# Latent projection moved from strided token chunks to contiguous token classes, with the rotary key part re-laid through DRAM

A Trainium2 kernel in Tile, reviewed for correctness before it was run.

## The reference

~~~python
import jax
import jax.numpy as jnp
from jax import lax
import numpy as np
D_MODEL = 1024
BATCH = 1
SEQ = 512
DEPTH = 2
CONV_WIDTH = 512
CONV_GROUPS = 8
CONV_K = 3
MLA_HEADS = 8
MLA_Q_LORA = 256
MLA_KV_LORA = 128
MLA_NOPE = 64
MLA_ROPE = 32
MLA_V = 64
MLA_QK = MLA_NOPE + MLA_ROPE
ROPE_THETA = 10000.0
DIL_PATTERNS = ((128, 1), (512, 4), (2048, 16))
DIL_GROUPS = len(DIL_PATTERNS)
DIL_HEADS = 8
DIL_HEAD_DIM = 64
DIL_WIDTH = DIL_HEADS * DIL_HEAD_DIM
N_BRANCH = 3
Q_BLOCK = 128
EPS = 1e-6
SPLIT_SIZES = ((CONV_WIDTH,) * 4
               + (MLA_Q_LORA, MLA_KV_LORA, MLA_ROPE, MLA_HEADS * MLA_V)
               + (DIL_GROUPS * DIL_WIDTH,) * 3 + (DIL_WIDTH,)
               + (N_BRANCH * D_MODEL,))
SPLIT_POINTS = tuple(int(v) for v in np.cumsum(SPLIT_SIZES)[:-1])
N_IN = int(sum(SPLIT_SIZES))
kernel_name = 'hybrid_gatedconv_mla_dilated_layer'
def rmsnorm(x, g):
    xf = x.astype(jnp.float32)
    y = xf * lax.rsqrt(jnp.mean(xf * xf, axis=-1, keepdims=True) + EPS)
    return (y * g.astype(jnp.float32)).astype(x.dtype)
def rope_tables(S):
    inv = ROPE_THETA ** (-jnp.arange(0, MLA_ROPE, 2, dtype=jnp.float32) / MLA_ROPE)
    ang = jnp.arange(S, dtype=jnp.float32)[:, None] * inv[None, :]
    return jnp.cos(ang), jnp.sin(ang)
def apply_rope(t, cos, sin):
    tf = t.astype(jnp.float32)
    t1, t2 = jnp.split(tf, 2, axis=-1)
    c = cos[None, :, None, :]
    s = sin[None, :, None, :]
    return jnp.concatenate([t1 * c - t2 * s, t2 * c + t1 * s], axis=-1).astype(t.dtype)
def alibi_slopes():
    n = DIL_GROUPS * DIL_HEADS
    m = 2.0 ** (-8.0 * jnp.arange(1, n + 1, dtype=jnp.float32) / n)
    return m.reshape(DIL_GROUPS, DIL_HEADS)
def causal_block_attention(q, k, v, scale):
    B, H, S, Dk = q.shape
    Dv = v.shape[-1]
    nqb = S // Q_BLOCK
    qb = q.reshape(B, H, nqb, Q_BLOCK, Dk).transpose(2, 0, 1, 3, 4)
    kf = k.astype(jnp.float32)
    vf = v.astype(jnp.float32)
    kpos = jnp.arange(S)
    def one_block(args):
        qblk, i = args
        s = jnp.einsum('bhqc,bhkc->bhqk', qblk.astype(jnp.float32), kf) * scale
        qpos = i * Q_BLOCK + jnp.arange(Q_BLOCK)
        s = jnp.where(kpos[None, :] <= qpos[:, None], s, -jnp.inf)
        p = jax.nn.softmax(s, axis=-1)
        return jnp.einsum('bhqk,bhkc->bhqc', p, vf)
    o = lax.map(one_block, (qb, jnp.arange(nqb)))
    return o.transpose(1, 2, 0, 3, 4).reshape(B, H, S, Dv)
def dilated_group_attention(q, k, v, slopes, dilation, n_back):
    B, S, H, hd = q.shape
    L = S // dilation
    nb = -(-L // Q_BLOCK)
    Lp = nb * Q_BLOCK
    def to_sub(t):
        return t.reshape(B, L, dilation, H, hd).transpose(0, 2, 3, 1, 4)
    qs = jnp.pad(to_sub(q).astype(jnp.float32), ((0, 0), (0, 0), (0, 0), (0, Lp - L), (0, 0)))
    qs = qs.reshape(B, dilation, H, nb, Q_BLOCK, hd)
    def windows(t):
        tp = jnp.pad(to_sub(t).astype(jnp.float32), ((0, 0), (0, 0), (0, 0), (Q_BLOCK, Lp - L), (0, 0)))
        tb = tp.reshape(B, dilation, H, nb + 1, Q_BLOCK, hd)
        return jnp.concatenate([tb[:, :, :, :-1], tb[:, :, :, 1:]], axis=4)
    kw = windows(k)
    vw = windows(v)
    qq = jnp.arange(Q_BLOCK)[:, None]
    kk = jnp.arange(2 * Q_BLOCK)[None, :]
    j = Q_BLOCK + qq - kk
    key_idx = (jnp.arange(nb)[:, None, None] - 1) * Q_BLOCK + kk[None]
    valid = (j >= 0) & (j <= n_back) & (key_idx >= 0)
    dist = (dilation * j).astype(jnp.float32)
    bias = -slopes.reshape(1, 1, H, 1, 1, 1) * dist
    scale = DIL_HEAD_DIM ** -0.5
    s = jnp.einsum('bdhnqc,bdhnkc->bdhnqk', qs, kw) * scale + bias
    s = jnp.where(valid, s, -jnp.inf)
    lse = jax.nn.logsumexp(s, axis=-1)
    p = jnp.exp(s - lse[..., None])
    o = jnp.einsum('bdhnqk,bdhnkc->bdhnqc', p, vw)
    o = o.reshape(B, dilation, H, Lp, hd)[:, :, :, :L]
    lse = lse.reshape(B, dilation, H, Lp)[:, :, :, :L]
    o = o.transpose(0, 3, 1, 2, 4).reshape(B, S, H, hd)
    lse = lse.transpose(0, 3, 1, 2).reshape(B, S, H)
    return o, lse
def hybrid_layer(x, norm_g, w_in, b_gate, conv_w, conv_b, q_a_norm_g, w_uq, kv_a_norm_g, w_ukv,
                 mla_q_norm_g, mla_k_norm_g, dil_q_norm_g, dil_k_norm_g,
                 w_out_a, w_out_b, w_out_c, w_o, cos, sin, slopes):
    B, S, _ = x.shape
    h = rmsnorm(x, norm_g)
    proj = h @ w_in
    (a_b, a_c, a_x, a_z, c_q, c_kv, k_pe, b_z, dq, dk, dv, c_z, gate_pre) = jnp.split(proj, SPLIT_POINTS, axis=-1)
    u = a_c * a_x
    up = jnp.pad(u, ((0, 0), (CONV_K - 1, 0), (0, 0)))
    conv = conv_b
    for tap in range(CONV_K):
        conv = conv + up[:, tap:tap + S] * conv_w[tap]
    y_a = a_b * conv * jax.nn.silu(a_z)
    q = (rmsnorm(c_q, q_a_norm_g) @ w_uq).reshape(B, S, MLA_HEADS, MLA_QK)
    kv = (rmsnorm(c_kv, kv_a_norm_g) @ w_ukv).reshape(B, S, MLA_HEADS, MLA_NOPE + MLA_V)
    k_nope, v = jnp.split(kv, [MLA_NOPE], axis=-1)
    k = jnp.concatenate([k_nope, jnp.broadcast_to(k_pe[:, :, None, :], (B, S, MLA_HEADS, MLA_ROPE))], axis=-1)
    q = rmsnorm(q, mla_q_norm_g)
    k = rmsnorm(k, mla_k_norm_g)
    q = jnp.concatenate([q[..., :MLA_NOPE], apply_rope(q[..., MLA_NOPE:], cos, sin)], axis=-1)
    k = jnp.concatenate([k[..., :MLA_NOPE], apply_rope(k[..., MLA_NOPE:], cos, sin)], axis=-1)
    o_b = causal_block_attention(q.transpose(0, 2, 1, 3), k.transpose(0, 2, 1, 3), v.transpose(0, 2, 1, 3),
                                 MLA_QK ** -0.5)
    o_b = o_b.transpose(0, 2, 1, 3).reshape(B, S, MLA_HEADS * MLA_V).astype(x.dtype)
    y_b = o_b * jax.nn.silu(b_z)
    dq = rmsnorm(dq.reshape(B, S, DIL_GROUPS, DIL_HEADS, DIL_HEAD_DIM), dil_q_norm_g[:, None, :])
    dk = rmsnorm(dk.reshape(B, S, DIL_GROUPS, DIL_HEADS, DIL_HEAD_DIM), dil_k_norm_g[:, None, :])
    dv = dv.reshape(B, S, DIL_GROUPS, DIL_HEADS, DIL_HEAD_DIM)
    outs = []
    lses = []
    for gi, (window, dilation) in enumerate(DIL_PATTERNS):
        o_g, lse_g = dilated_group_attention(dq[:, :, gi], dk[:, :, gi], dv[:, :, gi], slopes[gi],
                                             dilation, window // dilation)
        outs.append(o_g)
        lses.append(lse_g)
    alpha = jax.nn.softmax(jnp.stack(lses, axis=0), axis=0)
    o_c = jnp.sum(alpha[..., None] * jnp.stack(outs, axis=0), axis=0)
    o_c = o_c.reshape(B, S, DIL_WIDTH).astype(x.dtype)
    y_c = o_c * jax.nn.silu(c_z)
    g_a, g_b, g_c = jnp.split(jax.nn.sigmoid(gate_pre + b_gate), N_BRANCH, axis=-1)
    merged = g_a * (y_a @ w_out_a) + g_b * (y_b @ w_out_b) + g_c * (y_c @ w_out_c)
    return x + merged @ w_o
def setup_inputs(seed: int = 0) -> dict:
    key = jax.random.key(seed)
    ks = jax.random.split(key, 18)
    f32 = jnp.float32
    def nrm(k, shape, scale):
        return jax.random.normal(k, shape, f32) * scale
    def gain(k, shape):
        return 1.0 + 0.02 * jax.random.normal(k, shape, f32)
    Ld = DEPTH
    return {
        'x': jax.random.normal(ks[0], (BATCH, SEQ, D_MODEL), f32),
        'norm_g': gain(ks[1], (Ld, D_MODEL)),
        'w_in': nrm(ks[2], (Ld, D_MODEL, N_IN), D_MODEL ** -0.5),
        'b_gate': nrm(ks[3], (Ld, N_BRANCH * D_MODEL), 0.1),
        'conv_w': nrm(ks[4], (Ld, CONV_K, CONV_WIDTH), CONV_K ** -0.5),
        'conv_b': nrm(ks[5], (Ld, CONV_WIDTH), 0.02),
        'q_a_norm_g': gain(ks[6], (Ld, MLA_Q_LORA)),
        'w_uq': nrm(ks[7], (Ld, MLA_Q_LORA, MLA_HEADS * MLA_QK), MLA_Q_LORA ** -0.5),
        'kv_a_norm_g': gain(ks[8], (Ld, MLA_KV_LORA)),
        'w_ukv': nrm(ks[9], (Ld, MLA_KV_LORA, MLA_HEADS * (MLA_NOPE + MLA_V)), MLA_KV_LORA ** -0.5),
        'mla_q_norm_g': gain(ks[10], (Ld, MLA_QK)),
        'mla_k_norm_g': gain(ks[11], (Ld, MLA_QK)),
        'dil_q_norm_g': gain(ks[12], (Ld, DIL_GROUPS, DIL_HEAD_DIM)),
        'dil_k_norm_g': gain(ks[13], (Ld, DIL_GROUPS, DIL_HEAD_DIM)),
        'w_out_a': nrm(ks[14], (Ld, CONV_WIDTH, D_MODEL), CONV_WIDTH ** -0.5),
        'w_out_b': nrm(ks[15], (Ld, MLA_HEADS * MLA_V, D_MODEL), (MLA_HEADS * MLA_V) ** -0.5),
        'w_out_c': nrm(ks[16], (Ld, DIL_WIDTH, D_MODEL), DIL_WIDTH ** -0.5),
        'w_o': nrm(ks[17], (Ld, D_MODEL, D_MODEL), D_MODEL ** -0.5),
    }
def reference(x, norm_g, w_in, b_gate, conv_w, conv_b, q_a_norm_g, w_uq, kv_a_norm_g, w_ukv,
              mla_q_norm_g, mla_k_norm_g, dil_q_norm_g, dil_k_norm_g, w_out_a, w_out_b, w_out_c, w_o):
    cos, sin = rope_tables(x.shape[1])
    slopes = alibi_slopes()
    for l in range(DEPTH):
        x = hybrid_layer(x, norm_g[l], w_in[l], b_gate[l], conv_w[l], conv_b[l], q_a_norm_g[l], w_uq[l],
                         kv_a_norm_g[l], w_ukv[l], mla_q_norm_g[l], mla_k_norm_g[l], dil_q_norm_g[l],
                         dil_k_norm_g[l], w_out_a[l], w_out_b[l], w_out_c[l], w_o[l], cos, sin, slopes)
    return x
_drawn_inputs = setup_inputs
def setup_inputs(seed=0):
    import zlib
    import numpy as np
    out = dict(_drawn_inputs(seed))
    spreads = {}
    factors = {'norm_g': 2.786,
     'b_gate': 3.067,
     'conv_b': 5.87,
     'q_a_norm_g': 8.0,
     'kv_a_norm_g': 8.0,
     'mla_q_norm_g': 8.0,
     'mla_k_norm_g': 8.0,
     'dil_q_norm_g': 8.0,
     'dil_k_norm_g': 8.0}
    for name, (base, spread) in spreads.items():
        noise = np.random.default_rng([zlib.crc32(name.encode()), seed]).standard_normal(out[name].shape)
        drawn = base * np.exp(spread * noise) if base else spread * noise
        out[name] = jnp.asarray(drawn.astype(out[name].dtype))
    for name, factor in factors.items():
        out[name] = (out[name] * factor).astype(out[name].dtype)
    return out
~~~

## The kernel before

This version passed the check below.

Parts that the change does not touch are left out, as marked.

~~~python
from contextlib import ExitStack
import concourse.bass as bass
import concourse.tile as tile
from concourse import mybir
from concourse._compat import with_exitstack
F32 = mybir.dt.float32
F32R = mybir.dt.float32r
I32 = mybir.dt.int32
AF = mybir.ActivationFunctionType
ALU = mybir.AluOpType
AX = mybir.AxisListType
P = 128
S = 512
D = 1024
KD = D // P
NCH = S // P
DEPTH = 2
N_IN = 11168
EPS = 1e-6
MLA_SCALE = 96 ** -0.5
FAR = 1e30
HIGHEST = 3e38
W_AHEAD = 250
C8, C2, W_RAW, W_BUF = 2, 38, 5, 5
F_LORA, F_P1, F_P2, F_MLA, F_TAIL, N_TAIL = 24, 6, 10, 1.2, 5.0, 28
NV_POOL, N_WAKE = 1, 11
LAG, PV_LAG, T_LAG = 2, 2, 20
P1_AT, P2_AT = (0, 8, 16), (6, 14, 22)
L_STEPS = ((5, 7, 8), (2, 4, 8))
DIL_A, DIL_GAP, DIL_B, DIL_C = 8, 38, 3, 2
C_AB, C_AC, C_AX, C_AZ = 0, 512, 1024, 1536
C_LORA, W_LORA = 2048, 416
C_BZ, C_DIL, C_CZ, C_GATE = 2464, 2976, 7584, 8096
O_NORM, O_BG, O_CW, O_CB = 0, 8, 32, 44
O_QA, O_KVA, O_MQ, O_MK, O_DQ, O_DK, N_PRM = 48, 50, 51, 52, 53, 56, 59
@with_exitstack
def hybrid_kernel(ctx: ExitStack, tc: tile.TileContext, a: dict):
    nc = tc.nc
    cp = ctx.enter_context(tc.tile_pool(name="cp", bufs=1))
    hp = ctx.enter_context(tc.tile_pool(name="hp", bufs=1))
    wp = ctx.enter_context(tc.tile_pool(name="wp", bufs=4))
    sp = ctx.enter_context(tc.tile_pool(name="sp", bufs=2))
    dp = ctx.enter_context(tc.tile_pool(name="dp", bufs=2, space=bass.MemoryType.DRAM))
    pp = ctx.enter_context(tc.tile_pool(name="pp", bufs=2, space=bass.MemoryType.PSUM))
    ctx.enter_context(tc.manual_schedule(engines={mybir.EngineType.PE}))
    uid = [0]
    wlast = [None]
    def nm(s):
        uid[0] += 1
        return f"{s}_{uid[0]}"
    def psum(tag):
        return pp.tile([P, 512], F32, tag=tag, name=nm(tag), bufs=1 if tag in ("pv", "p1") else 2)
    def t8(shape, dt=F32):
        return sp.tile(shape, dt, tag="c8", name=nm("c8"), bufs=C8)
    def t2(shape, dt=F32):
        return sp.tile(shape, dt, tag="c2", name=nm("c2"), bufs=C2)
    def small(shape, tag, bufs=2):
        return sp.tile(shape, F32, tag=tag, name=nm(tag), bufs=bufs)
    ident = cp.tile([P, P], F32, name="ident")
    mask = cp.tile([P, S], F32, name="mask")
    cos2 = cp.tile([P, NCH, 32], F32, name="cos2")
    sin2 = cp.tile([P, NCH, 32], F32, name="sin2")
    ones = cp.tile([P, 1], F32, name="ones")
    nc.vector.memset(ones, 1.0)
    def load_constants():
        nc.sync.dma_start(ident, a["ident"])
        nc.sync.dma_start(mask, a["mask"])
        nc.sync.dma_start(cos2, a["cos2"])
        nc.sync.dma_start(sin2, a["sin2"])
    hhi = hp.tile([P, KD, S], F32R, name="hhi")
    hlo = hp.tile([P, KD, S], F32R, name="hlo")
    def rsqrt(y, v, shape):
        sh = sp.tile(shape, I32, tag="rs_i", name=nm("rs_i"), bufs=3)
        t = sp.tile(shape, F32, tag="rs_t", name=nm("rs_t"), bufs=3)
# ... lines 75 to 80 left out
    def split_weights(n, dmas, parts=1):
        with tc.high_priority(offset=max(0, min(W_AHEAD, tc.cur_priority - base[0]))):
            raw = wp.tile([P, 1024], F32, tag="wraw", name=nm("wraw"), bufs=W_RAW)
            for lo_, hi_, view, src in dmas:
                wlast[0] = nc.sync.dma_start(view(raw[:, lo_:hi_]), src)
            hi = wp.tile([P, 1024], F32R, tag="whi", name=nm("whi"), bufs=W_BUF)
            lo = wp.tile([P, 1024], F32R, tag="wlo", name=nm("wlo"), bufs=W_BUF)
            for i in range(parts):
                c = slice(i * n // parts, (i + 1) * n // parts)
                nc.scalar.copy(hi[:, c], raw[:, c])
                nc.vector.tensor_sub(lo[:, c], raw[:, c], hi[:, c])
        return hi, lo
    def mm3(out, lhs, rhs, start, stop):
        nc.tensor.matmul(out, lhs[0], rhs[0], start=start, stop=False)
        nc.tensor.matmul(out, lhs[0], rhs[1], start=False, stop=False)
        nc.tensor.matmul(out, lhs[1], rhs[0], start=False, stop=stop)
    def after_weights(dma):
        tc.add_manual_dep(dma.ins, wlast[0].ins.name,
                          mybir.DependencyInfo(mybir.DependencyClass.NoSync, mybir.DependencyReason.DATA),
                          reason="not before it is needed")
    def proj_t(wsrc, box, X=None):
        hi, lo = split_weights(1024, [(0, 1024, lambda t: t.rearrange("p (k n) -> p k n", k=KD), wsrc)])
        ps = psum("pj")
        for k in range(KD):
            cs = slice(k * P, (k + 1) * P)
            rhs = (X["hi"][k], X["lo"][k]) if X else (hhi[:, k], hlo[:, k])
            mm3(ps, (hi[:, cs], lo[:, cs]), rhs, k == 0, k == KD - 1)
            yield
        box.append(ps)
    def proj_n(wq, width, evac):
        for c in range(NCH):
            ps = psum("pj")
            for k in range(KD):
                hi, lo = wq[k // 2]
                cs = slice((k % 2) * width, (k % 2 + 1) * width)
                mm3(ps[:, :width], (of_class(hhi[:, k], c), of_class(hlo[:, k], c)), (hi[:, cs], lo[:, cs]), k == 0, k == KD - 1)
                if k == KD - 1:
                    evac(c, ps)
                yield
    def drain(g):
        for _ in g:
            pass
    def advance(g, n):
        for _ in range(n):
            if next(g, "end") == "end":
                return
    def tok_nat(c):
        return slice(c * P, (c + 1) * P)
    def of_chunk(t, c):
        return t[:, c::NCH]
    def of_class(t, r):
        return t[:, r * P:(r + 1) * P]
    def split_to(hi, lo, src):
        nc.scalar.copy(hi, src)
        nc.vector.tensor_sub(lo, src, hi)
    x_dram = a["xT"].rearrange("(k p) t -> p k t", p=P)
    out_dram = a["out"].rearrange("(k p) t -> p k t", p=P)
    x_src = x_dram
    def load_params(l, later=False):
        prm = small([P, N_PRM], "prm")
        ropeg = small([P, 2, 32], "ropeg")
        for dma in (nc.sync.dma_start(prm, a["prm"][l]), nc.sync.dma_start(ropeg, a["ropeg"][l])):
            if later:
                after_weights(dma)
        return prm, ropeg
    def new_x():
        return {"x": [], "hi": [], "lo": [], "acc": small([P, S], "acc", 1)}
    def take_chunk(X, k, prm):
        src = X["x"][k]
        hi, lo = t2([P, S], F32R), t2([P, S], F32R)
        X["hi"].append(hi)
        X["lo"].append(lo)
        g = prm[:, O_NORM + k:O_NORM + k + 1]
        if k == 0:
            nc.scalar.activation(X["acc"], src, AF.Square)
        else:
            sq = t2([P, S])
            nc.scalar.activation(sq, src, AF.Square)
            nc.vector.tensor_add(X["acc"], X["acc"], sq)
        nc.scalar.activation(hi, src, AF.Copy, scale=g)
        nc.vector.scalar_tensor_tensor(out=lo, in0=src, scalar=g, in1=hi, op0=ALU.mult, op1=ALU.subtract)
    wake = t2([P, P])
    nc.gpsimd.memset(wake, 1.0)
    ps = psum("tr")
    for _ in range(N_WAKE):
        nc.tensor.matmul(ps[:, :P], wake, wake, start=True, stop=True)
    X = new_x()
    base = [1 << 40]
    for l in range(DEPTH):
        w_in = a["w_in"][l].rearrange("(k p) n -> p k n", p=P)
        last = l == DEPTH - 1
        lat = t8([P, NCH, W_LORA])
        pl = [psum("sc"), psum("sc"), psum("pv"), psum("p1")]
        wl = {}
        def lora_w(k):
            n = W_LORA
            dmas = [(0, 2 * n, lambda t: t.rearrange("p (k n) -> p k n", k=2), w_in[:, k:k + 2, C_LORA:C_LORA + n])]
            if l == 0 and k == 0:
                dmas = [(i * n, (i + 1) * n, lambda t: t, w_in[:, i, C_LORA:C_LORA + n]) for i in range(2)]
            wl[k // 2] = split_weights(2 * n, dmas, parts=len(dmas))
        def lora(k0, k1):
            for k in range(k0, k1):
                if k // 2 not in wl:
                    lora_w(k)
                hi, lo = wl[k // 2]
                cs = slice((k % 2) * W_LORA, (k % 2 + 1) * W_LORA)
                for c in range(NCH):
                    mm3(pl[c][:, :W_LORA], (of_chunk(X["hi"][k], c), of_chunk(X["lo"][k], c)),
                        (hi[:, cs], lo[:, cs]), k == 0, k == KD - 1)
        def row_scale():
            psv = psum("tr")
            for c in range(NCH):
                nc.tensor.matmul(psv[:, c:c + 1], of_chunk(X["acc"], c), ones, start=True, stop=True)
            v = small([P, NCH], "nv")
            r = small([P, NCH], "nr")
            nc.vector.tensor_scalar(out=v, in0=psv[:, :NCH], scalar1=1.0 / D, scalar2=EPS, op0=ALU.mult, op1=ALU.add)
            rsqrt(r, v, [P, NCH])
            return r
        n0, n1, n2 = L_STEPS[l]
        if l == 0:
            with tc.manual_schedule(engines={mybir.EngineType.Activation, mybir.EngineType.DVE, mybir.EngineType.SP}):
                for k in range(KD):
                    for i in (k,) if k < 6 else (6, 7) if k == 6 else ():
                        X["x"].append(t2([P, S]))
                        nc.sync.dma_start(X["x"][i], x_dram[:, i])
                    if k == 0:
                        prm, ropeg = load_params(0)
                    take_chunk(X, k, prm)
                    if k % 2 == 0:
                        lora_w(k)
                load_constants()
                lora(0, n0)
                r = row_scale()
        else:
            lora(0, n0)
            r = row_scale()
        lora(n0, n1)
        psr = psum("tr")
        for c in range(NCH):
            nc.tensor.matmul(of_chunk(psr, c), r[:, c:c + 1].to_broadcast([P, P]), ident, start=True, stop=True)
        for k in range(KD):
            h32 = t2([P, S])
            nc.vector.scalar_tensor_tensor(out=h32, in0=X["x"][k], scalar=prm[:, O_NORM + k:O_NORM + k + 1],
                                           in1=psr, op0=ALU.mult, op1=ALU.mult)
            nc.scalar.copy(hhi[:, k], h32)
            nc.vector.tensor_sub(hlo[:, k], h32, hhi[:, k])
        lora(n1, n2)
        if l == 0:
            base[0] = tc.cur_priority
            psr_sb = t2([P, S])
            nc.scalar.copy(psr_sb, psr)
        prm2 = small([P, 24 + 4], "prm2")
        nc.vector.tensor_scalar(out=prm2[:, 0:24], in0=prm[:, O_BG:O_BG + 24], scalar1=0.5, scalar2=None, op0=ALU.mult)
        nc.vector.tensor_scalar(out=prm2[:, 24:27], in0=prm[:, O_DQ:O_DQ + 3], scalar1=-0.125, scalar2=None, op0=ALU.mult)
        nc.vector.tensor_scalar(out=prm2[:, 27:28], in0=prm[:, O_MQ:O_MQ + 1], scalar1=-MLA_SCALE, scalar2=None, op0=ALU.mult)
        rt = small([P, 2, 2, NCH, 32], "rt", 1)
        for i in range(2):
            g = ropeg[:, i].unsqueeze(1).to_broadcast([P, NCH, 32])
            nc.vector.tensor_tensor(out=rt[:, i, 0], in0=cos2, in1=g, op=ALU.mult)
            nc.vector.tensor_tensor(out=rt[:, i, 1], in0=sin2, in1=g, op=ALU.mult)
        ss = small([P, 12], "lss")
        junk = t2([P, S])
        for c in range(NCH):
            nc.scalar.activation(lat[:, c], pl[c][:, :W_LORA], AF.Copy, scale=r[:, c:c + 1])
            for i, (b, e) in enumerate(((0, 256), (256, 384), (384, 416))):
                nc.scalar.activation(junk[:, b:e], lat[:, c, b:e], AF.Square, accum_out=ss[:, 4 * i + c:4 * i + c + 1])
        lv = small([P, 8], "lv")
        lr = small([P, 8], "lr")
        nc.vector.tensor_scalar(out=lv[:, 0:4], in0=ss[:, 0:4], scalar1=1.0 / 256, scalar2=EPS, op0=ALU.mult, op1=ALU.add)
        nc.vector.tensor_scalar(out=lv[:, 4:8], in0=ss[:, 4:8], scalar1=1.0 / 128, scalar2=EPS, op0=ALU.mult, op1=ALU.add)
        rsqrt(lr, lv, [P, 8])
        for c in range(NCH):
            nc.vector.tensor_scalar(out=lat[:, c, 0:256], in0=lat[:, c, 0:256], scalar1=lr[:, c:c + 1], scalar2=None, op0=ALU.mult)
            nc.vector.tensor_scalar(out=lat[:, c, 256:384], in0=lat[:, c, 256:384], scalar1=lr[:, 4 + c:5 + c], scalar2=None, op0=ALU.mult)
        def rope(dst, src, which, shape):
            ta = rt[:, which, 0]
            tb = rt[:, which, 1]
            if len(shape) == 4:
                ta = ta.unsqueeze(2).to_broadcast(shape)
                tb = tb.unsqueeze(2).to_broadcast(shape)
            tt = t2([P, 2] + shape[1:])
            t0, t1 = tt[:, 0], tt[:, 1]
            nc.vector.tensor_tensor(out=t0, in0=src, in1=ta, op=ALU.mult)
            nc.vector.tensor_tensor(out=t1, in0=src, in1=tb, op=ALU.mult)
            nc.vector.tensor_add(dst[..., 0:16], t0[..., 0:16], t1[..., 16:32])
            nc.vector.tensor_add(dst[..., 16:32], t0[..., 16:32], t1[..., 0:16])
        kpe = small([P, NCH, 32], "kpe", 1)
        rope(kpe, lat[:, :, 384:416], 1, [P, NCH, 32])
        cqh, cql = [], []
        def lora_t():
            for f in range(3):
                ps = psum("tr")
                for c in range(NCH):
                    nc.tensor.transpose(ps[:, tok_nat(c)], lat[:, c, f * P:(f + 1) * P], ident)
                hi, lo = t2([P, S], F32R), t2([P, S], F32R)
                cqh.append(hi)
                cql.append(lo)
                g = prm[:, O_QA + f:O_QA + f + 1]
                nc.scalar.activation(hi, ps, AF.Copy, scale=g)
                nc.vector.scalar_tensor_tensor(out=lo, in0=ps, scalar=g, in1=hi, op0=ALU.mult, op1=ALU.subtract)
                yield
        half_y = {}
        def gate_y(y, which, f, zs):
            if (which, f) not in half_y:
                half_y[which, f] = zs
                return
            zs = half_y[which, f] if zs is None else zs
            nc.vector.scalar_tensor_tensor(out=y[f], in0=y[f], scalar=0.5, in1=zs, op0=ALU.mult, op1=ALU.mult)
        ob = {}
        w_uq = a["w_uq"][l].rearrange("(k p) n -> p k n", p=P)
        w_ukv = a["w_ukv"][l]
        mla = {}
        def mla_prep_w(p):
            o = 0 if p % 2 else 768
            dmas = [(o, o + 256, lambda t: t, w_ukv[:, p * 256:(p + 1) * 256])]
            if p % 2 == 0:
                dmas.insert(0, (0, 768, lambda t: t.rearrange("p (k n) -> p k n", k=2),
                                w_uq[:, :, p * 192:(p + 2) * 192]))
            mla[p] = {"w": split_weights(o + 256, dmas)}
        def mla_p1(p):
            m = mla[p]
            hi, lo = m["w"]
            even = p % 2 == 0
            if even:
# ... lines 305 to 317 left out
            for c in range(NCH):
                tk = tok_nat(c)
                if even:
                    ps = psum("p1")
                    for k in range(2):
                        cs = slice(k * 384, (k + 1) * 384)
                        mm3(ps[:, :384], (cqh[k][:, tk], cql[k][:, tk]), (hi[:, cs], lo[:, cs]), k == 0, k == 1)
                    nc.scalar.copy(natq[:, c], ps[:, :384])
                    sq = t2([P, 384])
                    nc.scalar.activation(sq, natq[:, c], AF.Square)
                    nc.vector.reduce_sum(s2[:, 4 * c:4 * c + 4], sq.rearrange("p (h d) -> p h d", h=4), axis=AX.X)
                    yield
                ps = psum("p1")
                mm3(ps[:, :256], (cqh[2][:, tk], cql[2][:, tk]), (hi[:, o:o + 256], lo[:, o:o + 256]), True, True)
                nc.scalar.copy(m["kv"][c // 2][:, c % 2], ps[:, :256])
                if c < NCH - 1:
# ... lines 334 to 336 left out
            for i in range(2):
                nc.scalar.activation(sk[:, 2 * i:2 * i + 2], halves[i][:, :, :, 0:64], AF.Square)
            nc.vector.reduce_sum(s2[:, 16:24], sk.rearrange("p c h d -> p (c h) d"), axis=AX.X)
            kv_ = s2[:, 16:24].rearrange("p (c h) -> p c h", h=2)
            nc.vector.tensor_tensor(out=kv_, in0=kv_, in1=ss[:, 8:12].unsqueeze(2).to_broadcast([P, NCH, 2]), op=ALU.add)
            f = slice(0 if even else 16, 24)
            nc.vector.tensor_scalar(out=v2[:, f], in0=s2[:, f], scalar1=1.0 / 96, scalar2=EPS, op0=ALU.mult, op1=ALU.add)
            rsqrt(r2[:, f], v2[:, f], [P, 24 - f.start])
            hq = slice(2 * (p % 2), 2 * (p % 2) + 2)
            nq = natq.rearrange("p c (h d) -> p c h d", h=4)[:, :, hq]
            rope(nq[:, :, :, 64:96], nq[:, :, :, 64:96], 0, [P, NCH, 2, 32])
            rq = m["rq"][:, 0:16].rearrange("p (c h) -> p c h", h=4)[:, :, hq].unsqueeze(3)
            nc.vector.tensor_tensor(out=nq, in0=nq, in1=rq.to_broadcast([P, NCH, 2, 96]), op=ALU.mult)
            vhl = []
            for i in range(2):
# ... lines 352 to 357 left out
                nc.gpsimd.tensor_tensor(out=halves[i][:, :, :, 0:64], in0=halves[i][:, :, :, 0:64],
                                        in1=rk.to_broadcast([P, 2, 2, 64]), op=ALU.mult)
                nc.vector.tensor_tensor(out=halves[i][:, :, :, 64:96],
                                        in0=kpe[:, 2 * i:2 * i + 2].unsqueeze(2).to_broadcast([P, 2, 2, 32]),
                                        in1=rk.to_broadcast([P, 2, 2, 32]), op=ALU.mult)
            m.update(vhl=vhl, qk=[])
            yield
        def mla_p2(p):
            m = mla[p]
            for h in range(2):
                qk = []
                m["qk"].append(qk)
                for i in range(2):
                    ps = psum("p1" if i else "tr")
                    for c in range(NCH):
                        o = (2 * (p % 2) + h) * 96
                        src = m["kv"][c // 2][:, c % 2, h * P:h * P + 96] if i else m["q"][:, c, o:o + 96]
                        nc.tensor.transpose(ps[:96, tok_nat(c)], src, ident)
                    g = prm[:96, O_MK:O_MK + 1] if i else prm2[:96, 27:28]
                    hi, lo = t2([P, S], F32R), t2([P, S], F32R)
# ... lines 378 to 384 left out
        def mla_scores(n):
# ... lines 386 to 388 left out
            ps = psum("sc")
            tk = tok_nat(c)
            mm3(ps[:, :n_], (qk[0][:96, tk], qk[1][:96, tk]), (qk[2][:96, :n_], qk[3][:96, :n_]), True, True)
            pr = t2([P, S])
            st = small([P, 4], "mst", 6)
            nc.vector.tensor_tensor_reduce(pr[:, :n_], ps[:, :n_], mask[:, S - n_:], op0=ALU.add, op1=ALU.min,
                                           scale=1.0, scalar=HIGHEST, accum_out=st[:, 0:1])
            nc.scalar.activation(pr[:, :n_], pr[:, :n_], AF.Exp, bias=st[:, 0:1], scale=-1.0, accum_out=st[:, 2:3])
            nc.vector.reciprocal(st[:, 3:4], st[:, 2:3])
            nc.gpsimd.tensor_scalar(out=pr[:, :n_], in0=pr[:, :n_], scalar1=st[:, 3:4], scalar2=1.0, op0=ALU.mult, op1=ALU.mult)
            mp[n] = pr
        def mla_trans(n):
# ... lines 401 to 406 left out
            for j in range(c + 1):
                nc.tensor.transpose(pst[:, tok_nat(j)], pr[:, tok_nat(j)], ident)
            qs = slice((c % 2) * P, (c % 2 + 1) * P)
            for j in range(0, c + 1, 2):
# ... lines 411 to 413 left out
        def mla_pv(i):
# ... lines 415 to 420 left out
            for j in range(nj):
                qo = P if j == nj - 1 else 0
                for t in range(2):
                    nc.tensor.matmul(po[:, qo:256], vhl[j][:, hh, :], pt[t][j // 2][:, j % 2, qo:256],
                                     start=(j == 0 and t == 0), stop=(j == nj - 1 and t == 1))
            own = slice(64 * hh, 64 * hh + 64)
# ... lines 427 to 429 left out
            if p not in ob:
                ob[p] = t2([P, S])
            dst = ob[p][own].rearrange("d (a c) -> d c a", c=NCH)[:, 2 * half:2 * half + 2]
            both = [t.rearrange("d (c a) -> d c a", c=2) for t in (po[own, 0:256], tmp[own])]
            nc.vector.tensor_add(dst, both[0], both[1])
            if hh == 1 and half == 1:
                gate_y(ob, "b", p, None)
# ... lines 437 to 465 left out
        def dil_group(p, g):
            if g == 0:
                bias = sp.tile([P, 2, S], F32, tag="bias", name=nm("bias"), bufs=1)
                after_weights(nc.sync.dma_start(bias, a["bias"][2 * p:2 * p + 2].rearrange("h p n -> p h n")))
                dil[p] = {"bias": bias, "qkt": [], "v": [], "nat": []}
            m = dil[p]
# ... lines 472 to 480 left out
            m["nat"].append(nat)
            m["v"].append(vt)
            def evac(c, ps):
                nc.scalar.copy(nat[:, c], ps[:, 0:256])
                nc.scalar.copy(vt[:, c], ps[:, 256:384])
            yield from proj_n(wq, 384, evac)
            if g == 0:
                vscr = dp.tile([S, P], F32, tag="vscr", name=nm("vscr"))
                nc.sync.dma_start(vscr.rearrange("(r p) d -> p r d", p=P), vt)
                nc.sync.dma_start(vt, vscr.rearrange("(p c) d -> p c d", p=P))
            s2 = small([P, 16], "s16a")
            v2 = small([P, 16], "s16b")
            r2 = small([P, 16], "s16c")
            for c in (0, 2):
                nc.scalar.activation(sq[:, c:c + 2], nat[:, c:c + 2], AF.Square)
                nc.vector.reduce_sum(s2[:, 4 * c:4 * c + 8], sq[:, c:c + 2].rearrange("p c (h d) -> p (c h) d", d=64), axis=AX.X)
            nc.vector.tensor_scalar(out=v2, in0=s2, scalar1=1.0 / 64, scalar2=EPS, op0=ALU.mult, op1=ALU.add)
            rsqrt(r2, v2, [P, 16])
            nv = nat.rearrange("p c (h d) -> p (c h) d", d=64)
            eng = nc.gpsimd if NV_POOL else nc.vector
            for i in (0, 8):
                eng.tensor_tensor(out=nv[:, i:i + 8], in0=nv[:, i:i + 8],
                                  in1=r2[:, i:i + 8].unsqueeze(2).to_broadcast([P, 8, 64]), op=ALU.mult)
        def dil_t(p, g):
            m = dil[p]
            nat = m["nat"][g]
            m["qkt"].append([])
            for i in range(2):
                ps = psum("tr")
                for c in range(NCH):
                    dst = ps.rearrange("p (c x) -> p x c", c=NCH)[:, 32 * c:32 * c + 32] if g == 0 else ps[:, tok_nat(c)]
                    nc.tensor.transpose(dst, nat[:, c, i * P:(i + 1) * P], ident)
                gg = prm2[:, 24 + g:25 + g] if i == 0 else prm[:, O_DK + g:O_DK + g + 1]
                if g == 0:
                    st = [t2([P, S], F32R) for _ in range(2)]
                    if i == 1:
                        lo = t2([P, S], F32R)
                    for h in range(2):
                        own = slice(64 * h, 64 * h + 64)
                        oth = slice(64 - 64 * h, 128 - 64 * h)
                        nc.scalar.activation(st[h][own], ps[own], AF.Copy, scale=gg[own])
                        if i == 1:
                            nc.scalar.activation(st[h][oth], ps[own], AF.Copy, scale=gg[own])
                        dst = lo[own] if i else st[h][oth]
                        nc.vector.scalar_tensor_tensor(out=dst, in0=ps[own], scalar=gg[own], in1=st[h][own],
                                                       op0=ALU.mult, op1=ALU.subtract)
                    m["qkt"][g] += [st, lo] if i else [st]
                else:
                    qt = t2([P, S])
                    nc.scalar.activation(qt, ps, AF.Copy, scale=gg)
                    m["qkt"][g].append(qt)
                yield
        def dil_scores(p):
            m = dil[p]
            qkts, bias = m["qkt"], m["bias"]
            e0 = m["e0"] = small([P, NCH, 2, 2], "e0")
            e12 = m["e12"] = small([P, NCH, 2, 2, 2], "e12")
            m["pr"] = [[], []]
            for g, c0, c1 in ((0, 0, 2), (0, 2, 4), (1, 0, 4), (2, 0, 4)):
                pss = [psum("sc") for _ in range(2)]
                pcs = [t2([P, S]) for _ in range(2)]
                blocks = []
                regions = []
                for c in range(c0, c1):
# ... lines 545 to 547 left out
                    else:
                        regions.append((c, c * P, P, tok_nat(c)))
                own = [slice(64 * h, 64 * h + 64) for h in range(2)]
                if g == 0:
                    q, k, lo = qkts[0]
                    for c, po_, n, ks in regions:
                        for h in range(2):
                            nc.tensor.matmul(pss[h][:, po_:po_ + n], q[h][:, tok_nat(c)], k[h][:, ks],
                                             start=c == c0, stop=False, skip_group_check=True)
                    for c, po_, n, ks in regions:
                        for h in range(2):
                            nc.tensor.matmul(pss[h][:, po_:po_ + n], q[h][own[h], tok_nat(c)], lo[own[h], ks],
                                             start=False, stop=c == c1 - 1, skip_group_check=True)
                else:
                    q, k = qkts[g]
                    for c, po_, n, ks in regions:
                        for h in range(2):
                            nc.tensor.matmul(pss[h][:, po_:po_ + n], q[own[h], tok_nat(c)], k[own[h], ks],
                                             start=True, stop=True)
                for c, po_, n, ks in regions:
                    for h in range(2):
                        b = bias[:, h, 256 - n:256] if g == 0 else bias[:, h, 128 + g * P:256 + g * P]
                        e_ = e12[:, c, g - 1, h] if g else e0[:, c, h]
                        blocks.append((pcs[h][:, po_:po_ + n], pss[h][:, po_:po_ + n], b, e_[:, 0:1], e_[:, 1:2]))
                for dst, src, b, mc, _ in blocks:
                    nc.vector.tensor_tensor_reduce(dst, src, b, op0=ALU.add, op1=ALU.min,
                                                   scale=1.0, scalar=HIGHEST, accum_out=mc)
                for dst, _, _, mc, sc_ in blocks:
                    nc.scalar.activation(dst, dst, AF.Exp, bias=mc, scale=-1.0, accum_out=sc_)
                for h in range(2):
                    m["pr"][h].append(pcs[h])
                yield
        def dil_weights(p):
            m = dil[p]
            e0, e12 = m["e0"], m["e12"]
            scr = dp.tile([S, 8], F32, tag="scr", name=nm("scr"))
            nc.sync.dma_start(scr.rearrange("(r p) v -> p r v", p=P), e12.rearrange("p r g h v -> p r (g h v)"))
            en = small([P, NCH, 2, 2, 2], "en")
            nc.sync.dma_start(en.rearrange("p c g h v -> p (c g h v)"), scr.rearrange("(p c) v -> p (c v)", p=P))
            mm = small([P, NCH, 2], "jm")
            nc.vector.tensor_tensor(out=mm, in0=e0[:, :, :, 0], in1=en[:, :, 0, :, 0], op=ALU.min)
# ... lines 589 to 607 left out
            scr2 = dp.tile([S, 4], F32, tag="scr2", name=nm("scr2"))
            nc.sync.dma_start(scr2.rearrange("(p c) v -> p (c v)", p=P), w12.rearrange("p c g h -> p (c g h)"))
            nc.sync.dma_start(w12p.rearrange("p r g h -> p r (g h)"), scr2.rearrange("(r p) v -> p r v", p=P))
            m["pt"] = []
            m["w"] = w0, w12p
        def dil_scale(p, h):
# ... lines 614 to 620 left out
            for g in range(2):
                for c in range(NCH):
                    pb = pr[2 + g][:, tok_nat(c)]
                    nc.vector.tensor_scalar(out=pb, in0=pb, scalar1=w12p[:, c, g, h:h + 1], scalar2=None, op0=ALU.mult)
        def dil_trans(p, h):
# ... lines 626 to 629 left out
            for j2 in range(2):
                pst = psum("tr")
                n = 512 if j2 == 0 else 384
                for j in (2 * j2, 2 * j2 + 1):
                    for c in (j, j + 1):
                        if c < NCH:
                            dst = (j % 2) * 256 + (c - j) * P
                            src = (c % 2) * 256 + (P if c == j else 0)
                            nc.tensor.transpose(pst[:, dst:dst + P], pr[c // 2][:, src:src + P], ident)
                pt.append(t2([P, S]))
                nc.vector.tensor_copy(pt[-1][:, :n], pst[:, :n])
# ... lines 641 to 644 left out
            for c in range(NCH):
                nc.tensor.transpose(pst[:, tok_nat(c)], pr[2][:, tok_nat(c)], ident)
            pt.append(t2([P, S]))
            nc.scalar.copy(pt[-1], pst)
            pt.append(p2)
            yield
        def dil_pv(p):
# ... lines 652 to 655 left out
            for g in range(3):
                for c in range(NCH):
                    for h in range(2):
# ... lines 659 to 663 left out
                        else:
                            out, rhs = of_class(po[hs[h]], c), pt[1 + g][:, tok_nat(c)]
                        nc.tensor.matmul(out, vs[g][:, c, hs[h]], rhs, start=(g == 0 and c == 0),
                                         stop=(g == 2 and c == 3), skip_group_check=True)
                if g == 2:
                    oc[p] = t2([P, S])
# ... lines 670 to 684 left out
        def silu2(ps):
            th = t2([P, S])
            nc.scalar.activation(th, ps, AF.Tanh, scale=0.5)
            nc.vector.scalar_tensor_tensor(out=th, in0=th, scalar=1.0, in1=ps, op0=ALU.add, op1=ALU.mult)
            return th
        def z_tile(col, src, which, f):
            box = []
# ... lines 692 to 695 left out
        def conv_tile(f):
# ... lines 697 to 699 left out
            def cw(tap):
                return prm[:, O_CW + tap * 4 + f:O_CW + tap * 4 + f + 1]
            box = []
            ac = t2([P, S])
# ... lines 704 to 715 left out
            for d in (1, 2):
                runs = [(cv[:, d * P:S], ac[:, 0:S - d * P])]
                for to, frm, n in ((32, 0, 96), (4, 96, 28), (1, 124, 3)):
                    runs.append((cv4[:, 0:d, to:to + n], ac4[:, 4 - d:4, frm:frm + n]))
                for dst, src in runs:
                    nc.vector.scalar_tensor_tensor(out=dst, in0=src, scalar=cw(2 - d), in1=dst, op0=ALU.mult, op1=ALU.add)
            yield from proj(C_AB)
            nc.vector.tensor_mul(cv, box[0], cv)
# ... lines 724 to 734 left out
        def gates():
            for d2 in range(KD // 2):
# ... lines 737 to 739 left out
                for i in range(3):
# ... lines 741 to 752 left out
                    for e in range(2):
                        ps = psum("sc")
                        for k in range(4):
                            cs = slice(k * 256 + e * P, k * 256 + e * P + P)
                            mm3(ps, (hi[:, cs], lo[:, cs]), ys[i, k], k == 0, k == 3)
                            yield
                        nc.vector.scalar_tensor_tensor(out=ths[e], in0=ths[e], scalar=1.0, in1=ps, op0=ALU.add, op1=ALU.mult)
# ... lines 760 to 825 left out
        if not last:
            prm, ropeg = load_params(l + 1, later=True)
            X = new_x()
            x_next = dp.tile([D, S], F32, tag="xnext", name="xnext", bufs=1).rearrange("(k p) t -> p k t", p=P)
        for dt in range(KD):
            hi, lo = split_weights(1024, [(0, 1024, lambda t: t.rearrange("p (k n) -> p k n", k=KD),
                                           w_o[:, :, dt * P:(dt + 1) * P])])
            xr = small([P, S], "xr")
            after_weights(nc.sync.dma_start(xr, x_src[:, dt]))
            ps = psum("pj")
            for k in range(KD):
                cs = slice(k * P, (k + 1) * P)
                mm3(ps, (hi[:, cs], lo[:, cs]), merged[k], k == 0, k == KD - 1)
            xo = t2([P, S])
            if not last:
                X["x"].append(xo)
            nc.vector.scalar_tensor_tensor(out=xo, in0=ps, scalar=0.5, in1=xr, op0=ALU.mult, op1=ALU.add)
            if last:
                nc.sync.dma_start(out_dram[:, dt], xo)
            else:
                nc.sync.dma_start(x_next[:, dt], xo)
                take_chunk(X, dt, prm)
        if not last:
            x_src = x_next
def _reorder(t):
    return t.reshape(4, 8, 4, 4, -1).transpose(3, 2, 1, 0, 4).reshape(t.shape)
def _restore(t):
    return t.reshape(4, 4, 8, 4, -1).transpose(3, 2, 1, 0, 4).reshape(t.shape)
def _constants():
    import numpy as np
# ... lines 856 to 861 left out
    def chunks(t):
        return np.ascontiguousarray(t[tok].reshape(P, NCH, 32))
    cos2 = chunks(np.concatenate([cos, cos], 1))
    sin2 = chunks(np.concatenate([sin, -sin], 1))
# ... lines 866 to 871 left out
    for h in range(8):
        bias[h, :, 0:256] = np.where((j >= 0) & (j <= P), slopes[0, h] * j.astype(f), f(FAR))
        bias[h, :, 256:384] = np.where(dist >= 0, slopes[1, h] * dist.astype(f), f(FAR))
        bias[h, :, 384:512] = np.where((dist >= 0) & (dist % 16 == 0), slopes[2, h] * dist.astype(f), f(FAR))
    return {"ident": np.eye(P, dtype=f), "mask": mask, "cos2": cos2, "sin2": sin2, "bias": bias}
def _layout(inputs):
    import numpy as np
    g = {k: np.asarray(v) for k, v in inputs.items()}
    def cols(t):
        return t.reshape(DEPTH, -1, P).transpose(0, 2, 1)
    ones32 = np.ones((DEPTH, 32), np.float32)
    zeros32 = np.zeros((DEPTH, 32), np.float32)
    def gain96(t):
        return np.concatenate([t[:, :64], ones32, zeros32], 1)[:, :, None]
    def gain64(t):
        return np.concatenate([t, t], 2).transpose(0, 2, 1)
    prm = np.concatenate([
        cols(g["norm_g"]), cols(g["b_gate"]), cols(g["conv_w"]), cols(g["conv_b"]), cols(g["q_a_norm_g"]),
# ... lines 890 to 898 left out
def kernel(**inputs):
# ... lines 900 to 904 left out
    aps = {k: nc.dram_tensor(k, v.shape, mybir.dt.from_np(v.dtype), kind="ExternalInput").ap()
           for k, v in arrays.items()}
    aps["out"] = nc.dram_tensor("out", (D, S), F32, kind="ExternalOutput").ap()
# ... lines 908 to 912 left out
~~~

## The change

The latent projection, the row-scale matmuls and the row-scale broadcast now read and write contiguous 128-column classes of the activations instead of every fourth column. The order that the MLA branch expects is restored afterwards: the three latent transposes scatter their PSUM columns through `to_chunks`, as the dilated branch already does. The 32 rotary key columns, which are never transposed there, take a round trip through a DRAM scratch into `kraw`. All later code should see the same layouts as before.

~~~diff
--- before.py
+++ after.py
@@ -125,10 +125,10 @@
             if next(g, "end") == "end":
                 return
     def tok_nat(c):
         return slice(c * P, (c + 1) * P)
-    def of_chunk(t, c):
-        return t[:, c::NCH]
+    def to_chunks(t, r):
+        return t.rearrange("p (c x) -> p x c", c=NCH)[:, 32 * r:32 * r + 32]
     def of_class(t, r):
         return t[:, r * P:(r + 1) * P]
     def split_to(hi, lo, src):
         nc.scalar.copy(hi, src)
@@ -184,14 +184,14 @@
                     lora_w(k)
                 hi, lo = wl[k // 2]
                 cs = slice((k % 2) * W_LORA, (k % 2 + 1) * W_LORA)
                 for c in range(NCH):
-                    mm3(pl[c][:, :W_LORA], (of_chunk(X["hi"][k], c), of_chunk(X["lo"][k], c)),
+                    mm3(pl[c][:, :W_LORA], (of_class(X["hi"][k], c), of_class(X["lo"][k], c)),
                         (hi[:, cs], lo[:, cs]), k == 0, k == KD - 1)
         def row_scale():
             psv = psum("tr")
             for c in range(NCH):
-                nc.tensor.matmul(psv[:, c:c + 1], of_chunk(X["acc"], c), ones, start=True, stop=True)
+                nc.tensor.matmul(psv[:, c:c + 1], of_class(X["acc"], c), ones, start=True, stop=True)
             v = small([P, NCH], "nv")
             r = small([P, NCH], "nr")
             nc.vector.tensor_scalar(out=v, in0=psv[:, :NCH], scalar1=1.0 / D, scalar2=EPS, op0=ALU.mult, op1=ALU.add)
             rsqrt(r, v, [P, NCH])
@@ -216,9 +216,9 @@
             r = row_scale()
         lora(n0, n1)
         psr = psum("tr")
         for c in range(NCH):
-            nc.tensor.matmul(of_chunk(psr, c), r[:, c:c + 1].to_broadcast([P, P]), ident, start=True, stop=True)
+            nc.tensor.matmul(of_class(psr, c), r[:, c:c + 1].to_broadcast([P, P]), ident, start=True, stop=True)
         for k in range(KD):
             h32 = t2([P, S])
             nc.vector.scalar_tensor_tensor(out=h32, in0=X["x"][k], scalar=prm[:, O_NORM + k:O_NORM + k + 1],
                                            in1=psr, op0=ALU.mult, op1=ALU.mult)
@@ -241,10 +241,16 @@
         ss = small([P, 12], "lss")
         junk = t2([P, S])
         for c in range(NCH):
             nc.scalar.activation(lat[:, c], pl[c][:, :W_LORA], AF.Copy, scale=r[:, c:c + 1])
-            for i, (b, e) in enumerate(((0, 256), (256, 384), (384, 416))):
+            for i, (b, e) in enumerate(((0, 256), (256, 384))):
                 nc.scalar.activation(junk[:, b:e], lat[:, c, b:e], AF.Square, accum_out=ss[:, 4 * i + c:4 * i + c + 1])
+        kraw = small([P, NCH, 32], "kraw", 1)
+        kscr = dp.tile([S, 32], F32, tag="kscr", name=nm("kscr"))
+        nc.sync.dma_start(kscr.rearrange("(r p) d -> p r d", p=P), lat[:, :, 384:416])
+        nc.sync.dma_start(kraw, kscr.rearrange("(p c) d -> p c d", p=P))
+        for c in range(NCH):
+            nc.scalar.activation(junk[:, 0:32], kraw[:, c], AF.Square, accum_out=ss[:, 8 + c:9 + c])
         lv = small([P, 8], "lv")
         lr = small([P, 8], "lr")
         nc.vector.tensor_scalar(out=lv[:, 0:4], in0=ss[:, 0:4], scalar1=1.0 / 256, scalar2=EPS, op0=ALU.mult, op1=ALU.add)
         nc.vector.tensor_scalar(out=lv[:, 4:8], in0=ss[:, 4:8], scalar1=1.0 / 128, scalar2=EPS, op0=ALU.mult, op1=ALU.add)
@@ -264,15 +270,15 @@
             nc.vector.tensor_tensor(out=t1, in0=src, in1=tb, op=ALU.mult)
             nc.vector.tensor_add(dst[..., 0:16], t0[..., 0:16], t1[..., 16:32])
             nc.vector.tensor_add(dst[..., 16:32], t0[..., 16:32], t1[..., 0:16])
         kpe = small([P, NCH, 32], "kpe", 1)
-        rope(kpe, lat[:, :, 384:416], 1, [P, NCH, 32])
+        rope(kpe, kraw, 1, [P, NCH, 32])
         cqh, cql = [], []
         def lora_t():
             for f in range(3):
                 ps = psum("tr")
                 for c in range(NCH):
-                    nc.tensor.transpose(ps[:, tok_nat(c)], lat[:, c, f * P:(f + 1) * P], ident)
+                    nc.tensor.transpose(to_chunks(ps, c), lat[:, c, f * P:(f + 1) * P], ident)
                 hi, lo = t2([P, S], F32R), t2([P, S], F32R)
                 cqh.append(hi)
                 cql.append(lo)
                 g = prm[:, O_QA + f:O_QA + f + 1]
@@ -507,9 +513,9 @@
             m["qkt"].append([])
             for i in range(2):
                 ps = psum("tr")
                 for c in range(NCH):
-                    dst = ps.rearrange("p (c x) -> p x c", c=NCH)[:, 32 * c:32 * c + 32] if g == 0 else ps[:, tok_nat(c)]
+                    dst = to_chunks(ps, c) if g == 0 else ps[:, tok_nat(c)]
                     nc.tensor.transpose(dst, nat[:, c, i * P:(i + 1) * P], ident)
                 gg = prm2[:, 24 + g:25 + g] if i == 0 else prm[:, O_DK + g:O_DK + g + 1]
                 if g == 0:
                     st = [t2([P, S], F32R) for _ in range(2)]
~~~

## The check

The check is the build for the chip, then a run in the instruction-level simulator with its race detector on. The run must end, and the outputs must be finite and agree with the reference within bounds. The ways it can end:

A. it passes
B. a data race: two accesses to the same memory (SBUF, PSUM or DRAM) that nothing orders, a PSUM bank conflict among them
C. a semaphore race: a wait that different increments can meet, or an increment or clear that is not ordered with a wait and can change what the wait sees
D. deadlock or hang: instructions wait on each other for ever, whether the build finds the cycle, the simulator stops, or the run times out
E. NaN or inf turns up in an output or on the way
F. wrong values: finite, but they differ from the reference by more than the check allows
G. a read of memory that was never written or still holds another tile's data, or an access out of bounds
H. the build refuses the kernel: no space, an operand or instruction that the hardware rules do not allow, or a check of the builder such as low-precision accumulation
I. the chip stops the program with an error

## The review, before the run

**Layout.** This is the main risk, so it comes first. `_reorder` puts token 128a+16b+4c+d at position 128d+32c+4b+a. The old `lat[p, c]` held position 4p+c, and the new `lat[p, r]` holds position 128r+p.

- **Row scale.** `row_scale` takes `of_class(X["acc"], c)`, so `r[p, c]` belongs to position 128c+p. That matches `pl[c]` in the `AF.Copy, scale=r[:, c:c + 1]` evacuation.
- **Broadcast.** `psr` gets `of_class(psr, c)` from `r[:, c]` against `ident`, so column 128c+n holds the scale of position 128c+n. `h32` and `psr_sb` therefore see position order, as before.
- **Latent transposes.** The old column c·128+p stood for position 4p+c. In class r, partition p=4x+c is position 4(32r+x)+c, so it must land in column c·128+32r+x. `to_chunks(ps, r)` has element [x, c] at exactly c·128+32r+x, walked as x·4+c. For r=1, partition 6 (x=1, c=2) this gives position 134 and column 289, and the old rule gives 2·128+33=289. The four classes cover all 512 columns once.
- **Rotary part.** `"(r p) d -> p r d"` writes row 128r+p, and `"(p c) d -> p c d"` reads row 4p+c into `kraw[p, c]`. This is the old chunk layout, and it matches `cos2`, `sin2`, `rt` and the later `ss[:, 8:12]` add.
- **Statistics.** `ss[:, 0:8]` is in class order and only scales `lat` rows of the same class. `ss[:, 8:12]` now comes from `kraw` in chunk order. All 12 columns are written.

**Ordering of the new DMAs.** ACT writes `lat[:, :, 384:416]`, SP reads it into `kscr`, and SP reads `kscr` into `kraw`. ACT and DVE then read `kraw`. All of these are Tile tiles, so Tile generates the waits. The existing `vscr` path uses the same two rearranges, the same pool and the same queue. The later in-place scaling of `lat` touches only columns 0:384, which are disjoint from the DMA source.

**PSUM.** The strided fp32 transpose output has the shape and pattern that `dil_t` used for `g == 0` in the passing version. A transpose's start clears bits and not data, and no group accumulates in that bank. The `psr` matmuls become contiguous, each a closed group in its own 128 columns.

**Slots and deadlock.**
- `junk` now keeps its `c2` slot until the four Squares on `kraw`. The `tt` tile of `rope` is first written only after `kraw` lands, so later `c2` tiles wait for the round trip.
- That chain is PE lora matmuls, ACT copy, two SP DMAs, then ACT and DVE. None of it needs a later PE instruction, so the manual PE order closes no cycle.
- SP is manual only inside the `l == 0` block, which ends before these DMAs.
- `kraw` has one buffer, and its layer-0 readers (the Squares and `rope`) depend on nothing in layer 1. `kscr` has two buffers for two layers.

**Space.** `kraw` adds 4·32·4 = 512 bytes per partition. The large visible tags are `c2` 38·2048, the weights 15·4096, `hhi`/`hlo` 32768, `c8` at least 2·6656, `bias` 4096 and `xr` 4096. With the visible small tiles the total is a little over 200 KiB of the roughly 208 KiB usable that the Trainium skill's "SBUF — State Buffer" page gives. Some tiles are in omitted lines, so the margin cannot be closed exactly.

**Removed name.** All four shown uses of `of_chunk` are replaced, two of them in a single line. An omitted use would raise a NameError. The multi-chunk scatter that is visible, in `mla_pv`, uses its own `rearrange`.

**Numerics.** Products and accumulation order over k are unchanged, and rows only move between partitions. The DMA is a plain fp32 copy.

**Shapes.** `kraw[:, c]` and `junk[:, 0:32]` are both [128, 32]. `rope` gets [P, 4, 32] operands as before.

The place that deserves the least trust is the `kscr`/`kraw` round trip, for its extra buffer and its longer hold on `c2`.

A 86%, B 2%, C 1%, D 3%, E 0.5%, F 2.5%, G 1%, H 3.5%, I 0.5%.

Forecast: A

## The result

The version passed the check. It also gave the right result on a Trainium2 chip.

## Why

The version passes because the projection changes which token sits in which partition, and the consumers of the latents that need the old order get it back exactly. The result settles the pass. The index work below is read from the code, and no run with a part left out is shown.

**The two orders.** In the old code `t[:, c::NCH]` put position 4p+c in `lat[p, c]`. With `of_class` the same cell holds position 128r+p. `_reorder` sends token 128a+16b+4c+d to position 128d+32c+4b+a. A class is therefore one residue of the token modulo 4, and a chunk is one block of 128 consecutive tokens. The MLA branch needs chunks, because its scores use key prefixes such as `qk[2][:96, :n_]`.

**Latents 0 to 383.** `nc.tensor.transpose(to_chunks(ps, c), lat[:, c, f * P:(f + 1) * P], ident)` sends partition 4x+y of class r to column 128y+32r+x. That cell is position 128r+4x+y = 4(32r+x)+y, which belongs in chunk y, partition 32r+x. The four classes fill all 512 columns once, so `cqh` and `cql` look as before. Keeping `ps[:, tok_nat(c)]` would have left class order there, and the causal prefixes would have taken the wrong keys. That slip is not run.

**Latents 384 to 415.** These are never transposed at this point. They go through `kscr`, written as `"(r p) d -> p r d"` and read as `"(p c) d -> p c d"`, so `kraw[p, c]` is position 4p+c. `cos2` and `sin2` come from `t[tok].reshape(P, NCH, 32)`, the same order. Had `rope` kept reading `lat`, cell [1, 0] would hold position 1 and be rotated by the table entry of position 4. The values would be finite and wrong; not run.

**Statistics.** `ss[:, 0:8]` scales rows of `lat`, so class order is right there. `ss[:, 8:12]` is added to key sums in chunk order inside `mla_p1`, so it has to be taken from `kraw`, and the loop over `kraw[:, c]` does that. Leaving the third range in the old Square loop would have paired one token's rotary norm with another token's key. That slip is not run.

**Row scale.** `row_scale`, the `lora` matmuls that fill `pl[c]` and the broadcast into `psr` all moved to `of_class` together. `r[p, c]` is the scale of position 128c+p in all three. Changing only one of them would have scaled values by another position's factor; that is not run.

**Ordering.** The Trainium skill's page "DMA: Bandwidth & Descriptors" states that a DMA reading what an earlier one wrote is not ordered by sharing its queue and has to wait for completion. Here `lat`, `kscr` and `kraw` are all tiles, so the framework places those waits. The passing version already used this pattern with `vscr`. The race detector accepted it.

**Slots and space.** The `kraw` chain is earlier PE matmuls, an ACT copy, two SP transfers, then ACT and DVE. No step in it needs a later PE instruction, so the hand-fixed PE order closes no cycle. `kraw` adds 512 bytes per partition, and the build found room.

**Not settled.** Neither a speed gain nor the cost of the round trip is shown. The exact SBUF margin is not shown either.

## On a chip

The skill page "DMA: Bandwidth & Descriptors" reports stale reads on hardware when nothing waits for completion. The race detector covers DRAM and found no unordered access to `kscr`. This version also gave the right result on a Trainium2 chip, which agrees with that; no timing from either run is shown.

## The review in hindsight

The forecast was right. The deciding step was the index check under "Layout": "it must land in column c·128+32r+x", set against what `to_chunks` really addresses, with one numeric case (class 1, partition 6, column 289). The same care on `ss[:, 8:12]` and on the `kscr` rearranges closed the two other consumers of the moved order.

The slot argument also held: it listed the chain behind `kraw` and found no later PE instruction in it. Two points stayed open in the review, the SBUF total and a possible omitted use of `of_chunk`. It said that the margin could not be closed exactly from the visible lines and that an omitted use would raise a NameError. The successful build and run showed that the tiles fit and that no such error occurs. No real flaw stands out.

## What to carry to other kernels

When a change moves which token sits in which partition, list every reader of the moved tile and write down the order each one needs, including tables and statistics that are added later. Check each restoring step with at least one index that is not a fixed point of the permutation, and check that the destinations cover the whole range once. If the restoring step is a round trip through DRAM, confirm that the read waits for the write's completion, because a shared queue does not order the two.
